# A change to a kernel

A Trainium2 kernel in raw Bass. Each change is traced through the code before it is run; then its result is given, and at the end why.

## The inputs

From the reference program:

~~~python
D_MODEL = 1024
BATCH = 1
SEQ = 512
DEPTH = 2
CHUNK = 64
N_META = 16
ROPE_THETA = 500000.0
ROPE_FRACTION = 4
NORM_EPS = 1e-6
HGRN_HEADS = 4
HGRN_HEAD_DIM = 128
HGRN_WIDTH = HGRN_HEADS * HGRN_HEAD_DIM
ATT_HEADS = 8
ATT_KV_HEADS = 2
ATT_HEAD_DIM = 64
ATT_GROUP = ATT_HEADS // ATT_KV_HEADS
ATT_WIDTH = ATT_HEADS * ATT_HEAD_DIM
ATT_KV_WIDTH = ATT_KV_HEADS * ATT_HEAD_DIM
IDX_HEADS = 8
IDX_HEAD_DIM = 32
TOPK_MAX = 256
Q_BLOCK = 128
N_BRANCHES = 2
N_GROUPS = 4
EXPERTS_PER_GROUP = 8
N_EXPERTS = N_GROUPS * EXPERTS_PER_GROUP
EXPERT_TOP_K = 2
EXPERT_FF = D_MODEL // 4
IN_SPLITS = (HGRN_WIDTH, HGRN_WIDTH, HGRN_WIDTH, HGRN_WIDTH,
             ATT_WIDTH, ATT_KV_WIDTH, ATT_KV_WIDTH,
             IDX_HEADS * IDX_HEAD_DIM, IDX_HEAD_DIM, IDX_HEADS,
             D_MODEL, D_MODEL)
IN_WIDTH = sum(IN_SPLITS)
kernel_name = "hybrid_hgrn2_dsa_hiermoe_streaming"
_drawn_inputs = setup_inputs
def setup_inputs(seed: int = 0) -> dict:
    key = jax.random.key(seed)
    ks = jax.random.split(key, 20)
    f32 = jnp.float32
    nrm = lambda k, shape, s: jax.random.normal(k, shape, f32) * s
    D = D_MODEL
    return {
        "x": nrm(ks[0], (BATCH, SEQ, D), 1.0),
        "meta_tokens": nrm(ks[1], (N_META, D), 1.0),
        "mix_norm_g": 1.0 + nrm(ks[2], (DEPTH, D), 0.02),
        "w_in": nrm(ks[3], (DEPTH, D, IN_WIDTH), D ** -0.5),
        "hgrn_lb_logits": nrm(ks[4], (DEPTH, HGRN_WIDTH), 0.5),
        "hgrn_norm_g": 1.0 + nrm(ks[5], (DEPTH, HGRN_WIDTH), 0.02),
        "idx_k_norm_g": 1.0 + nrm(ks[6], (DEPTH, IDX_HEAD_DIM), 0.02),
        "w_branch_hgrn": nrm(ks[7], (DEPTH, HGRN_WIDTH, D), HGRN_WIDTH ** -0.5),
        "w_branch_dsa": nrm(ks[8], (DEPTH, ATT_WIDTH, D), ATT_WIDTH ** -0.5),
        "w_out": nrm(ks[9], (DEPTH, D, D), D ** -0.5),
        "ffn_norm_g": 1.0 + nrm(ks[10], (DEPTH, D), 0.02),
        "router_group_w": nrm(ks[11], (DEPTH, D, N_GROUPS), D ** -0.5),
        "router_group_b": nrm(ks[12], (DEPTH, N_GROUPS), 0.01),
        "router_expert_w": nrm(ks[13], (DEPTH, D, N_EXPERTS), D ** -0.5),
        "router_expert_b": nrm(ks[14], (DEPTH, N_EXPERTS), 0.01),
        "w_expert_gate": nrm(ks[15], (DEPTH, N_EXPERTS, D, EXPERT_FF), D ** -0.5),
        "w_expert_up": nrm(ks[16], (DEPTH, N_EXPERTS, D, EXPERT_FF), D ** -0.5),
        "w_expert_down": nrm(ks[17], (DEPTH, N_EXPERTS, EXPERT_FF, D), EXPERT_FF ** -0.5),
        "final_norm_g": 1.0 + nrm(ks[18], (D,), 0.02),
    }
def setup_inputs(seed=0):
    import zlib
    import numpy as np
    out = dict(_drawn_inputs(seed))
    spreads = {}
    factors = {}
    for name, (base, spread) in spreads.items():
        noise = np.random.default_rng([zlib.crc32(name.encode()), seed]).standard_normal(out[name].shape)
        drawn = base * np.exp(spread * noise) if base else spread * noise
        out[name] = __import__('jax').numpy.asarray(drawn.astype(out[name].dtype))
    for name, factor in factors.items():
        out[name] = (out[name] * factor).astype(out[name].dtype)
    return out
~~~

## The kernel

This version passes the check below. Parts that the changes do not touch are left out, as marked.

~~~python
from contextlib import ExitStack
import concourse.bass as bass
from concourse import mybir
import numpy as np
F32 = mybir.dt.float32
F32R = mybir.dt.float32r
I32 = mybir.dt.int32
U8 = mybir.dt.uint8
ALU = mybir.AluOpType
ACT = mybir.ActivationFunctionType
AX = mybir.AxisListType.X
P = 128
D = 1024
KC = D // P
SEQ, NMETA = 512, 16
LT = SEQ + NMETA
DEPTH = 2
EPS = 1e-6
NT = 5
T0 = [0, 16, 144, 272, 400]
TS = [16, 128, 128, 128, 128]
W = [16, 144, 272, 400, 528]
TOPK = min(256, LT // 4)
HH, HD = 4, 128
AH, AD = 8, 64
IH, ID = 8, 32
NG, EPG = 4, 8
NE = NG * EPG
FF = D // 4
SLOTS = 64
XBLK = (2 * LT) // SLOTS
NBLK = NE + XBLK
# ... lines 33 to 43 stand in the diff
for _c, _q in UNITS:
    _e = "v" if _c in VSPLIT else "p"
    LOW[_c, _q] = ("low_" + _e, 1 + len([u for u in LOW.values() if u[0] == "low_" + _e]))
HIGH_AFTER = {**{("hi", q): ("k2", NT - 1) for q in range(4)}, **{("hf", q): ("hi", NT - 1) for q in range(4)},
              **{("hq", q): ("hf", q) for q in range(4)}, **{("ga0", q): ("hq", q) for q in range(4)},
              **{("ga1", q): ("ga", q) for q in range(4)}, **{("gb1", q): ("ga", 4 + q) for q in range(4)},
              **{("hg", q): ("gb", 4 + q) for q in range(4)}, **{("gb0", q): ("hg", q) for q in range(4)},
              **{("wo0", q): ("gb", q) for q in range(4)},
              **{("wb", q): ("qk", NT - 1, AH - 1) for q in range(4)},
              **{("wo1", q): ("wb", 7) for q in range(4)}}
# ... lines 54 to 56 left out
HP = HH // 2
STEPS = HP * (LEVELS - 1)
# ... lines 59 to 80 left out
def output_order():
    done = []
    for half, i in [(0, 0), (0, 1), (0, 2), (0, 3), (1, 0), (1, 1), (1, 2), (1, 3), (0, 4), (1, 4)]:
# ... lines 84 to 86 left out
        done.append((half, i))
        k = len(done) - 2
# ... lines 89 to 93 left out
def plan_jobs():
    jobs, last = [], {}
    def add(*names):
# ... lines 97 to 106 stand in the diff
    for c in ("hf", "hq"):
        last[c] = add(*[(c, j) for j in range(HH)])
    add(*GATES[0:8])
# ... lines 110 to 133 left out
        last[c] = jobs.index(key)
# ... lines 135 to 143 left out
PER = dict(
    pe_done=NJ, dve=DVE_OPS, act=ACT_OPS, ss_ready=0, rms_ready=2 * NT, xn_ready=2 * NT, ksq_ready=1,
    kn_ready=1, rope_i=1, rope_a=1, gs0=48, gs1=48, gs2=32, gs3=64, ga_in0=64, ga_in1=64, gb_in=16, rs_ready=1, e_ready=HH, lnf_ready=HH, k_ready=HH, hk_ready=HH, f_done=HH, rel_used=32, d_ready=STEPS + HP, ex_ready=STEPS + 2 * HP, qe_ready=STEPS,
    qb_ready=HP, kw_ready=HP, sq_ready=HH, ya_ready=1, mx_ready=40, p_ready=40, pn_ready=40, pt_used=20, mg_ready=8,
    xw0=48, xw1=32, rt_ready=2, rt_exp=2, c_ready=1, ab_ready=1, idx_ready=1, base_ready=1, sct_ready=1, xg_clear=1, am2_ready=1,
    g_load=32, par_load=48, lb_ready=1, lb_ln=1, xg0=16 * NE // 2, xg1=16 * NE // 2, t_done=NE, x_ready=NE, g_done=NE,
# ... lines 150 to 189 left out
        np.broadcast_to(np.arange(64.0), (P, 64)), np.broadcast_to(np.arange(NBLK, dtype=float), (P, NBLK)),
        np.broadcast_to(np.arange(NE, dtype=float), (P, NE)),
# ... lines 192 to 199 left out
def program(nc, a, out):
    _, sizes, _ = shape_constants()
    with ExitStack() as ctx:
        start = {}
        def sb(name, shape, dt=F32):
            start[name] = -(-nc.sbuf_base // 32) * 32
            return ctx.enter_context(nc.sbuf_tensor(name, shape, dt))
# ... lines 207 to 213 stand in the diff
        gu_ring = sb("gu_ring", [P, 2, 4096])
        dn_ring = sb("dn_ring", [P, 2, 2048])
        r1 = sb("r1", [P, 3 * 2560])
        pr = sb("pr", [P, 4224])
        r2 = sb("r2", [P, 3168 + 1584 + 2560])
        AT = sb("AT", [P, HH, NT, P])
        sc = sb("sc", [P, NT, 4 + LT])
        vA = sb("vA", [P, NT, 2 * AD])
        S0 = sb("S", [P, HH, HD])
        diag = S0[:, :, :].rearrange("p h (j t) -> p h j t", t=BLK)
        ptb = sb("ptb", [P, 2, 1024])
        consts = sb("tables", [P, sum(sizes)])
        lvm = sb("masks_u8", [P, INNER, BLK], U8)
        small = sb("small", [P, 1300])
        qtok = r1[:, 0:NT * 1064].rearrange("p (i n) -> p i n", i=NT)
        hq, hk, hb = (r1[:, n * 2560:n * 2560 + HH * LT].rearrange("p (h t) -> p h t", h=HH) for n in range(3))
# ... lines 230 to 242 left out
        k3f = pr[:, 2048:2048 + LT]
# ... lines 244 to 254 left out
        gu_low = [rounded(f"gate_up_low{u}", "gu_ring", 4096 * u, 4096) for u in range(2)]
# ... lines 256 to 265 left out
        gB = ptb[:, 0, :]
        rel = ptb[:, :, 0:LT]
        S = [S0, ptb[:, 1, 0:HH * HD].rearrange("p (h e) -> p h e", h=HH)]
# ... lines 269 to 273 left out
        ident, ones, tri, rope_a, rope_i, io64, ioblk, ioe, descg, desce, kthr, tokid, halfid, reset = (
# ... lines 275 to 278 left out
        def tiny(n):
            at_[0] += n
            return small[:, at_[0] - n:at_[0]]
        ss, rms, rstd = tiny(NT), tiny(NT), tiny(NT)
        kss, krms = tiny(NT), tiny(NT)
        ik_g = tiny(ID)
        iw = tiny(NT * IH).rearrange("p (i h) -> p i h", i=NT)
        hn_g = tiny(HH)
        lb, lb1, lom, llb, lbz = tiny(HH), tiny(HH), tiny(HH), tiny(HH), tiny(HH)
# ... lines 288 to 294 stand in the diff
        wcomb = tiny(2 * NT).rearrange("p (a i) -> p a i", a=2)
        early, late = [0], [6400]
        def rte(n):
            early[0] += n
            return r1[:, early[0] - n:early[0]]
        def rtl(n):
            late[0] += n
            assert late[0] <= 7312, late
            return r2[:, late[0] - n:late[0]]
# ... lines 304 to 326 left out
        lbl = sb("lbl", [P, 2, HH])
        counters = sb("counters", [P, 2, P], F32R)
# ... lines 329 to 336 left out
        sga = [r2[:, 4224:4224 + LT], r1[:, 6784:6784 + LT]]
        gate_ring = r2[:, 3168:3168 + 3 * LT].rearrange("p (u t) -> p u t", u=3)
        def gate_row(n):
            return gate_ring[:, n % 3, :] if n < 8 else sgb[:, n - 4, :] if n < SLOT3 else osq[:, n - SLOT3, :]
        Csr = rounded("chosen_r", "r1", rt_cs, NT * NE).rearrange("p (i n) -> p i n", i=NT)
        Bmr = rounded("block_r", "ptb", 0, 2 * NT * NBLK).rearrange("p (a n) -> p a n", n=NBLK)
        Amr = rounded("slot_r", "ptb", 512, 2 * NT * P).rearrange("p (a n) -> p a n", n=P)
        xh = rounded("x_high", "xnT", 0, KC * LT).rearrange("p (c t) -> p c t", c=KC)
        xl = rounded("x_low", "resid", 0, KC * LT).rearrange("p (c t) -> p c t", c=KC)
# ... lines 346 to 359 stand in the diff
        ps = ctx.enter_context(nc.psum_tensor("ps", [P, 4096], F32))
        def slab(n):
            return ps[:, (n % 4) * 1024:(n % 4 + 1) * 1024]
        def halves(u):
            return slab(3)[:, u * 512:u * 512 + FF].rearrange("p (j s) -> p j s", j=2)
        def job_slab(job):
            return slab(JOBS[job])
        def wide(job):
            first = 512 - LT // 2 if job[0] not in ("ix", "qk") or W[job[1]] == LT else 0
            return job_slab(job)[:, first:first + LT]
# ... lines 370 to 374 left out
        yrow = nc.dram_tensor("yrow", (2 * LT * 2, D // 2), F32, kind="Internal").ap()
        def bc(ap, axis, n):
# ... lines 377 to 379 left out
            return ap.broadcast_to(shape)
        xslices = [(0, 0, NMETA, "meta", 0)] + [(i, 0, TS[i], "x", T0[i] - NMETA) for i in range(1, NT)]
        block = ctx.enter_context(nc.Block())
        def settle(eng):
# ... lines 384 to 395 stand in the diff
                    return sem[name], L * PER[name] + (START.get(name, 0) + k)
                def rows(name, per, r):
# ... lines 398 to 405 stand in the diff
                    settle(sp)
                    if name in ("wa", "wb"):
                        w = a["w_branch_hgrn" if name == "wa" else "w_branch_dsa"]
                        sp.dma_start(slot.rearrange("p (c n) -> p c n", c=4),
                                     w[bass.ds(L * 512, 512), :].rearrange("(c p) n -> p c n", p=P)).then_inc(
                                         sem[f"gu{n % 2}"], 16)
                    elif name[:2] == "wo":
                        c0 = 512 * int(name[2])
                        sp.dma_start(slot.rearrange("p (c n) -> p c n", c=8),
                                     a["w_out"][bass.ds(L * D, D), c0:c0 + 512].rearrange("(c p) n -> p c n", p=P)).then_inc(
                                         sem[f"gu{n % 2}"], 16)
                    else:
                        c0, nn = {"k3": (C_IK, 40), "k2": (C_AK, 512), "k1": (C_AQ, 512), "hi": (C_HI, 512),
                                  "hf": (C_HF, 512), "hq": (C_HQ, 512), "hg": (C_HG, 512), "ga0": (C_GA, 512),
                                  "ga1": (C_GA + 512, 512), "gb0": (C_GB, 512), "gb1": (C_GB + 512, 512)}[name]
                        sp.dma_start(slot[:, 0:8 * nn].rearrange("p (c n) -> p c n", c=8),
                                     a["w_in"][bass.ds(l * D, D), c0:c0 + nn].rearrange("(p c) n -> p c n", p=P)).then_inc(
                                         sem[f"gu{n % 2}"], 16)
                def load_gate_up(e, b):
                    for m, name in enumerate(("w_expert_gate", "w_expert_up")):
                        sp.dma_start(wgu[b][:, m, :, :],
                                     a[name][bass.ds((L * NE + e) * D, D), :].rearrange("(p c) f -> p c f", p=P)).then_inc(
                                         sem[f"wg{b}"], 16)
                def load_down(e, b):
                    for j in range(2):
# ... lines 431 to 436 stand in the diff
                            sp.wait_ge(*at("cb_done", 2 * (i + 1) - 2 * NT))
                            settle(sp)
                            sp.dma_start(hrow[T0[i]:T0[i] + TS[i], :], h[0:TS[i], i, :]).then_inc(sem["h_out"], 16)
                    if name == "wb":
# ... lines 441 to 447 left out
                    if name == "wo0":
# ... lines 449 to 452 left out
                        sp.wait_ge(*at("pe_done", JOBS[("pv", NT - 1, 1)] + 1))
                        settle(sp)
# ... lines 455 to 461 stand in the diff
                            sem["rw_load"], 16)
                        sp.wait_ge(*at("h_out", 16 * NT))
# ... lines 464 to 467 left out
                sp.wait_ge(*at("pe_done", LAST["wb"] + 1))
# ... lines 469 to 471 left out
                sp.wait_ge(*at("pe_done", LAST["wo0"] + 1))
# ... lines 473 to 475 left out
                sp.wait_ge(*at("pe_done", LAST["wo1"] + 1))
# ... lines 477 to 492 left out
                def load(e, b, down_too=True):
# ... lines 494 to 496 left out
                    if down_too:
                        sp.wait_ge(*at("d_done", e - RING))
# ... lines 499 to 507 left out
                sp.wait_ge(*at("d_done", NE - RING - 1))
# ... lines 509 to 516 left out
                sp.wait_ge(*at("d_done", NE - 4))
# ... lines 518 to 522 left out
                sp.wait_ge(sem["ov_yd"], L * (16 * XBLK) + 16 * XBLK)
# ... lines 524 to 529 left out
            for i in range(1, NT):
                sp.wait_ge(sem["fin_y"], i + 1)
                sp.dma_start(out[T0[i] - NMETA:T0[i] - NMETA + TS[i], :], h[:, i, :]).then_inc(sem["out_done"], 16)
            sp.wait_ge(sem["out_done"], 16 * (NT - 1))
        @block.tensor
        def _(pe):
            mm, tr = nc.tensor.matmul, nc.tensor.transpose
            pe.wait_ge(sem["const_load"], 48)
            pe.wait_ge(sem["init"], INITS)
            for L in range(DEPTH):
                def at(name, k):
                    return sem[name], L * PER[name] + (START.get(name, 0) + k)
# ... lines 542 to 545 left out
                def freed(job):
                    pe.wait_ge(*at(f"free{JOBS[job] % 4}", JOBS[job] // 4 + 1))
# ... lines 548 to 551 left out
                def norm_transposes(job, k0, i):
# ... lines 553 to 555 left out
                    for c in range(KC):
                        last = tr(s[:, c * P:c * P + TS[i]], xn[0:TS[i], i % 2, c:D:KC], ident[0:TS[i], 0:TS[i]])
# ... lines 558 to 560 left out
                def token_major(name, n, x_low, job, tiles=range(NT), by_row=False):
                    low_parts(name, 3)
                    _, wh, wl = parts(name)
# ... lines 564 to 569 stand in the diff
                                    for r in range(0, P, BLK):
                                        last = mm(s[r:r + TS[0], 0:P], x0[:, c, :], w[:, c, 4 * r:4 * r + P].bitcast(F32),
                                                  start=c == 0 and m == 0, stop=c == KC - 1 and m == 1, tile_position=(0, r))
                            last.then_inc(sem["pe_done"], 1)
                            continue
                        for c in range(KC):
                            if by_row:
                                pe.wait_ge(*at("ml_ready", c + 1))
                                settle(pe)
                            for k, (x, w) in enumerate(((xh, wh), (xh, wl), (x_low, wh))):
                                last = mm(s[0:TS[i], 0:n], x[:, c, T0[i]:T0[i] + TS[i]], w[:, c, :],
                                          start=c == 0 and k == 0, stop=c == KC - 1 and k == 2)
                        last.then_inc(sem["pe_done"], 1)
# ... lines 583 to 589 left out
                def project(name, key, j0, n, q0=0):
                    _, wh, wl = parts(name)
                    for j in range(q0, q0 + n):
# ... lines 593 to 595 left out
                        o = wide((key, j0 + j - q0))[0:40 if name == "k3" else P]
                        for lo, hi in ((0, LT // 2), (LT // 2, LT)):
                            for c in range(KC):
                                for k, (w, x) in enumerate(((wh, xh), (wh, xl), (wl, xh))):
                                    last = mm(o[:, lo:hi], w[:, c, quarter(name, j)], x[:, c, lo:hi],
                                              start=c == 0 and k == 0, stop=c == KC - 1 and k == 2)
# ... lines 602 to 610 stand in the diff
                settle(pe)
# ... lines 612 to 618 stand in the diff
                    settle(pe)
                    n = TS[i]
                    idn = ident[0:n, 0:n]
                    tr(s[:, 0:n], qtok[0:n, i, 768:896], idn)
                    tr(s[:, 128:128 + n], qtok[0:n, i, 896:1024], idn)
# ... lines 624 to 857 left out
                def down(e, u, b, use):
# ... lines 859 to 866 left out
                    last.then_inc(sem["d_done"], 1)
# ... lines 868 to 894 left out
                with pe.If(n_over > 0):
                    with pe.Fori(0, XBLK) as x:
                        def ov(name, k=1):
                            return sem[name], (L * XBLK + x) * OV[name] + k * OV[name]
# ... lines 899 to 922 left out
                        pe.sem_inc(sem[name], XBLK)
        @block.vector
# ... lines 925 to 945 stand in the diff
                    dve.wait_ge(sem[f"yg{2 * i + c}"], 16 * (l + 1))
                    if c:
# ... lines 948 to 950 left out
            for L in range(DEPTH):
                n_ = [0]
                def at(name, k):
                    return sem[name], L * PER[name] + (START.get(name, 0) + k)
# ... lines 955 to 962 left out
                def done(job):
                    dve.wait_ge(*at("pe_done", JOBS[job] + 1))
                def free(job):
                    return sem[f"free{JOBS[job] % 4}"], 1
                def freed(job):
                    dve.wait_ge(*at(f"free{JOBS[job] % 4}", JOBS[job] // 4 + 1))
                def low_part(name, q):
                    dve.wait_ge(*at("part_high", UNITS[name, q] + 1))
                    w, high, low = parts(name)
                    cols = quarter(name, q)
                    tt(low[:, :, cols], w[:, :, cols], high[:, :, cols].bitcast(F32), ALU.subtract).then_inc(sem["low_v"], 1)
                def norm_row(k0, i):
                    dve.wait_ge(*at("rms_ready", k0 + i + 1))
                    dve.wait_ge(*at("g_load", 16 * (1 + (k0 > 0))))
                    link(V.reciprocal(rstd[:, i:i + 1], rms[:, i:i + 1]))
                    n = TS[i]
                    if i >= 2:
                        done(("xt2" if k0 else "xt", i - 2))
                        if k0:
# ... lines 982 to 996 stand in the diff
                            combine(L - 1, i + 1)
                        norm_row(0, i)
# ... lines 999 to 1002 left out
                for i in range(NT):
                    dve.wait_ge(*at("xh_ready", i + 1))
# ... lines 1005 to 1010 stand in the diff
                ts(lom, lom, 1e-37, None, ALU.max).then_inc(sem["lb_ready"], 1)
                link(ts(lbz, lb, 1e-18, NEG, ALU.is_lt, ALU.mult))
                dve.wait_ge(*at("lb_ln", 1))
                link(tt(llb, llb, lbz, ALU.add))
                ik = qtok[:, :, 1024:1056]
                freed(("k3t", 0))
                ikq = rt[:, 0:NT * ID].rearrange("p (i d) -> p i d", i=NT)
                link(tt(ikq, ik, ik, ALU.mult))
                V.tensor_reduce(kss, ikq, AX, ALU.add).then_inc(sem["ksq_ready"], 1)
                ts(iw, qtok[:, :, 1056:1064], IH ** -0.5 * ID ** -0.5, None, ALU.mult)
                dve.wait_ge(*at("ksq_ready", 1))
# ... lines 1022 to 1033 left out
                dve.wait_ge(*at("kn_ready", 1))
# ... lines 1035 to 1043 left out
                V.tensor_copy(kdup[:, :, 1, :, :], bc(qtok[:, :, 512 + AD:512 + 2 * AD], 2, 2)).then_inc(sem["rope_a"], 1)
# ... lines 1045 to 1050 left out
                def gate_out(j):
# ... lines 1052 to 1055 left out
                    stt(l1, em, lom[:, j:j + 1], l1, ALU.add, ALU.subtract).then_inc(sem["k_ready"], 1)
# ... lines 1057 to 1077 left out
                def differences(m):
# ... lines 1079 to 1085 left out
                    tt(e[:, :, :, 0, :], mid, b[:, :, :, 0, :], ALU.subtract).then_inc(sem["d_ready"], 1)
# ... lines 1087 to 1207 left out
                def score_max(m):
# ... lines 1209 to 1214 left out
                    V.tensor_tensor_reduce(out=pb[0:n, hd, 0:W[i]], in0=wide(("qk", i, hd))[0:n, 0:W[i]], in1=sc[0:n, i, 4:4 + W[i]],
                                           scale=1.0, scalar=SCALAR_MIN, op0=ALU.add, op1=ALU.max,
# ... lines 1217 to 1365 left out
                def product(e, u):
                    dve.wait_ge(*at("si_done", e + 1))
                    dve.wait_ge(*at("d_done", e - 1))
# ... lines 1369 to 1381 left out
                with dve.If(n_over > 0):
                    with dve.Fori(0, XBLK) as x:
                        dve.wait_ge(sem["ov_si"], L * XBLK + x + 1)
# ... lines 1385 to 1389 left out
            dve.wait_ge(sem["fin_g"], 16)
            for i in range(NT):
# ... lines 1392 to 1394 left out
                dve.wait_ge(sem["fin_rms"], i + 1)
                V.reciprocal(rstd[:, i:i + 1], rms[:, i:i + 1]).then_inc(sem["fin_r"], 1)
                dve.wait_ge(sem["fin_r"], i + 1)
                stt(h[0:n, i, :], h[0:n, i, :], rstd[0:n, i:i + 1], gB[0:n, :], ALU.mult, ALU.mult).then_inc(sem["fin_y"], 1)
# ... lines 1399 to 1410 stand in the diff
                    return sem[name], L * PER[name] + (START.get(name, 0) + k)
                def link(ins):
# ... lines 1413 to 1415 left out
                def done(job):
                    act.wait_ge(*at("pe_done", JOBS[job] + 1))
                def free(job):
                    return sem[f"free{JOBS[job] % 4}"], 1
                def freed(job):
                    act.wait_ge(*at(f"free{JOBS[job] % 4}", JOBS[job] // 4 + 1))
                def load_scale(weight):
                    act.dma_start(gB, a[weight][bass.ds(L, 1), :].broadcast_to([P, D])).then_inc(sem["g_load"], 16)
                def row_rms(i):
                    n = TS[i]
                    link(A(pr[0:n, 2048:3072], h[0:n, i, :], ACT.Square, accum_out=ss[0:n, i:i + 1]))
                    A(rms[:, i:i + 1], ss[:, i:i + 1], ACT.Sqrt, scale=1.0 / D, bias=eps_t).then_inc(sem["rms_ready"], 1)
                def first_rows(to, job):
                    for q in range(4):
                        last = A(to[:, q * P:(q + 1) * P], job_slab(job)[BLK * q:BLK * q + NMETA, 0:P], ACT.Copy)
                    last.then_inc(*free(job))
                def high_part(name, q):
                    n = CHUNKS.index(name)
                    act.wait_ge(*at(f"gu{n % 2}", 16 * (n // 2 + 1)))
                    if (name, q) in HIGH_AFTER:
                        done(HIGH_AFTER[name, q])
                    settle(act)
# ... lines 1438 to 1483 stand in the diff
                    if m >= 2:
                        act.wait_ge(*at("rel_used", m - 1))
                    A(rel[0:TS[i], m % 2, 0:W[i]], wide(("ix", i, hd))[0:TS[i], 0:W[i]], ACT.Relu).then_inc(*free(("ix", i, hd)))
                for i in range(NT):
                    done(("it", i))
                    A(ixT[:, :, T0[i]:T0[i] + TS[i]], job_slab(("it", i))[:, 0:384].rearrange("p (c t) -> p c t", c=3)[:, :, 0:TS[i]],
                      ACT.Copy).then_inc(*free(("it", i)))
                for kind, i, hd in index_order():
                    if kind == "hi":
# ... lines 1493 to 1495 left out
                        else:
                            A(vH[0:TS[i], i, :], job_slab(("hi", i))[0:TS[i], 0:512], ACT.Copy).then_inc(*free(("hi", i)))
                    elif kind == "at":
                        done(("at", i))
                        A(aqk[:, :, T0[i]:T0[i] + TS[i]], job_slab(("at", i))[:, 0:768].rearrange("p (c t) -> p c t", c=6)[:, :, 0:TS[i]],
                          ACT.Copy).then_inc(*free(("at", i)))
# ... lines 1502 to 1505 left out
                def gate_out(n):
# ... lines 1507 to 1511 left out
                    A(gate_row(n), wide((name, c)), ACT.Sigmoid).then_inc(*free((name, c)))
# ... lines 1513 to 1517 left out
                def log_gates(j):
# ... lines 1519 to 1524 left out
                    A(e, e, ACT.Ln, bias=one_t, scale=lb[:, j:j + 1]).then_inc(sem["lnf_ready"], 1)
                def key_rows(j):
                    act.wait_ge(*at("k_ready", j + 1))
                    A(hk[:, j, :], fb[:, 3, j % 2, :], ACT.Exp).then_inc(sem["hk_ready"], 1)
                freed(("at", NT - 1))
                settle(act)
                for j in range(HH):
                    done(("hf", j))
                    A(hb[:, j, :], wide(("hf", j)), ACT.Copy, scale=-1.0).then_inc(*free(("hf", j)))
# ... lines 1534 to 1539 left out
                for j in range(HH):
                    done(("hq", j))
                    A(hq[:, j, :], wide(("hq", j)), ACT.Copy).then_inc(*free(("hq", j)))
# ... lines 1543 to 1553 left out
                def level_exp(m):
                    act.wait_ge(*at("d_ready", m + 1))
                    e = decay[:, m % 4, :, T0[first_tile(m % 7 + 1)]:]
                    A(e, e, ACT.Exp).then_inc(sem["ex_ready"], 1)
# ... lines 1558 to 1639 left out
                for c in range(2, 4):
                    A(yh[:, c, :], ybT[:, c, :], ACT.Copy).then_inc(sem["yh_ready"], 1)
                for c in range(8):
# ... lines 1643 to 1645 left out
                    A(xh[:, c, :], mrg[:, c, :], ACT.Copy).then_inc(sem["mh_ready"], 1)
# ... lines 1647 to 1649 left out
                for job in output_order():
# ... lines 1651 to 1655 left out
                    elif job[0] == "xt2":
# ... lines 1657 to 1659 left out
                        A(xnT[:, :, T0[i]:T0[i] + TS[i]], job_slab(("xt2", i)).rearrange("p (c t) -> p c t", c=KC)[:, :, 0:TS[i]],
                          ACT.Copy).then_inc(*free(("xt2", i)))
                act.wait_ge(*at("rt_ready", 1))
                A(ge, ge, ACT.Exp).then_inc(sem["rt_exp"], 1)
                act.wait_ge(*at("rt_ready", 2))
                A(ed, dd, ACT.Exp).then_inc(sem["rt_exp"], 1)
                def gate_up_out(e, u):
                    act.wait_ge(*at("g_done", e + 1))
                    act.wait_ge(*at("ft_done", e - 1))
                    A(guo[:, u, :], slab(1)[:, u * 512:u * 512 + FF], ACT.Copy).then_inc(sem["ge_done"], 1)
# ... lines 1670 to 1673 left out
                def rows_out(e, u, first=False):
                    act.wait_ge(*at("d_done", e + 1))
                    if not first:
                        act.wait_ge(*at(f"yd{u}", (e - u) * 8))
                    A(ysb[:, u, :], slab(2)[:, u * 512:(u + 1) * 512], ACT.Copy).then_inc(sem["y_done"], 1)
# ... lines 1679 to 1694 left out
                with act.If(n_over > 0):
                    with act.Fori(0, XBLK) as x:
                        def ov(name):
                            return sem[name], (L * XBLK + x) * OV[name] + OV[name]
                        act.wait_ge(*ov("ov_t"))
                        A(xgT.rearrange("p c s -> p (c s)"), slab(0)[:, 0:512], ACT.Copy).then_inc(sem["ov_xt"], 1)
# ... lines 1701 to 1703 left out
                        A(yov, slab(2)[:, 0:512], ACT.Copy).then_inc(sem["ov_y"], 1)
# ... lines 1705 to 1708 left out
            act.wait_ge(sem["d_done"], DEPTH * PER["d_done"] + START["d_done"])
            act.dma_start(gB, a["final_norm_g"].broadcast_to([P, D])).then_inc(sem["fin_g"], 16)
            for i in range(NT):
                n = TS[i]
                act.wait_ge(sem["cb_done"], (DEPTH - 1) * PER["cb_done"] + START["cb_done"] + 2 * (i + 1))
                A(pr[0:n, 2048:3072], h[0:n, i, :], ACT.Square, accum_out=ss[0:n, i:i + 1]).then_inc(sem["fin_ss"], 1)
                act.wait_ge(sem["fin_ss"], i + 1)
                A(rms[:, i:i + 1], ss[:, i:i + 1], ACT.Sqrt, scale=1.0 / D, bias=eps_t).then_inc(sem["fin_rms"], 1)
# ... lines 1717 to 1726 stand in the diff
                    return sem[name], L * PER[name] + (START.get(name, 0) + k)
                def low_part(name, q):
                    pool.wait_ge(*at("part_high", UNITS[name, q] + 1))
                    w, high, low = parts(name)
                    cols = quarter(name, q)
                    G.tensor_tensor(low[:, :, cols], w[:, :, cols], high[:, :, cols].bitcast(F32), ALU.subtract).then_inc(
                        sem["low_p"], 1)
                for name in SPLIT[:SPLIT.index("gb1")]:
# ... lines 1735 to 1737 left out
                    if name == "k2":
                        pool.wait_ge(*at("cb_done", 0))
                        settle(pool)
                        G.memset(r1[:, 0:NT * 1064], 0.0).then_inc(sem["r1_clear"], 1)
                        G.memset(AT[:, :, :, :], 0.0)
                        G.memset(S0[:, :, :], 0.0).then_inc(sem["at_clear"], 1)
# ... lines 1744 to 1748 left out
                for hd in range(HH):
                    pool.wait_ge(*at(*freed_at(("ot", NT - 1))))
                    q_ = hq[:, hd, :]
                    G.tensor_tensor(osq[:, hd, :], q_, q_, ALU.mult).then_inc(sem["sq_ready"], 1)
                for q in range(2, 4):
                    low_part("gb0", q)
                for q in range(4):
                    if q in (1, 2):
                        for c in ((0, 1) if q == 1 else (2, 3)):
                            pool.wait_ge(*at("yh_ready", c + 1))
                            G.tensor_tensor(yl[:, c, :], ybT[:, c, :], yh[:, c, :].bitcast(F32), ALU.subtract).then_inc(sem["yl_ready"], 1)
# ... lines 1760 to 1762 left out
                G.memset(xg[0:SLOTS, :, :], 0.0).then_inc(sem["xg_clear"], 1)
# ... lines 1764 to 1790 left out
                with pool.If(n_over > 0):
                    pool.wait_ge(*at("d_done", NE))
                    settle(pool)
                    with pool.Fori(0, XBLK) as x:
                        def ov(name, k=0):
                            return sem[name], (L * XBLK + x) * OV[name] + OV[name]
                        ex = pool.value_load(xei[0:1, bass.ds(x, 1)], min_val=0, max_val=NE - 1)
                        for m, name in enumerate(("w_expert_gate", "w_expert_up")):
                            pool.dma_start(ovw[:, m * 2048:(m + 1) * 2048],
                                           a[name][bass.ds((L * NE + ex) * D, D), :].rearrange("(p c) f -> p (c f)", p=P)).then_inc(sem["ov_w"], 16)
                        pool.dma_start(ovw[:, 4096:6144].rearrange("p (j n) -> p j n", j=2),
                                       a["w_expert_down"][bass.ds((L * NE + ex) * FF, FF), :].rearrange("(j p) n -> p j n", p=P)).then_inc(
                                           sem["ov_w"], 16)
                        G.tensor_copy(stage[:, 0:1], idx[:, bass.ds(x + NE, 1)]).then_inc(sem["ov_stg"], 1)
                        G.tensor_copy(stage_out[:, 0:1], sct[:, bass.ds(x + NE, 1)]).then_inc(sem["ov_stg"], 1)
# ... lines 1806 to 1817 left out
def kernel(x, meta_tokens, mix_norm_g, w_in, hgrn_lb_logits, hgrn_norm_g, idx_k_norm_g, w_branch_hgrn,
# ... lines 1819 to 1823 left out
    arrays = dict(
# ... lines 1825 to 1827 left out
        hgrn_norm_g=hgrn_norm_g.reshape(DEPTH, HH, P).transpose(0, 2, 1).reshape(DEPTH * P, HH), idx_k_norm_g=idx_k_norm_g,
        w_branch_hgrn=w_branch_hgrn.reshape(-1, D), w_branch_dsa=w_branch_dsa.reshape(-1, D), w_out=w_out.reshape(-1, D),
        ffn_norm_g=ffn_norm_g, router_w=np.concatenate([router_group_w, router_expert_w], -1).reshape(DEPTH * D, NG + NE),
        router_b=np.concatenate([router_group_b, router_expert_b], -1),
# ... lines 1832 to 1840 left out
~~~

## The check

Each version is built for the chip and then run in the instruction-level simulator with its race detector on. The run must end, and the outputs must be finite and agree with the reference within bounds. A version can fail by a data race, a semaphore race, a deadlock, NaN or inf, wrong values, a read of memory that it has not written, or a refusal by the build. The simulator fills memory that was never written with NaN and refuses most reads of bytes that still belong to an earlier tile. The race detector takes semaphore waits and drains, with what follows from them, as order. Queue order serves between TensorE's matmuls and transposes, except in the row-tile case below; on another engine it does not order a compute instruction's write after an earlier compute instruction's read, whatever the distance. It also counts as data races, when nothing orders them, two engines on one PSUM bank and 32-partition quadrant, reads included; two matmuls from different row tiles of one tiling mode into one bank and quadrant; and two Pool instructions in which different Q7 cores both read or both write the same 16 partitions, the cores being counted from each operand's start partition. A wait on an engine's compute instruction covers its earlier compute instructions. Most reads of SBUF or PSUM bytes last written under another tensor's name are refused, padding included.

## Change 1, to the kernel above

~~~diff
--- before.py
+++ after.py
@@ -33,11 +33,11 @@
 KMAX = LT // SLOTS
 REPL, HIDDEN, SENT, NEG = -3e38, -2e38, 3e38, -1e30
 SCALAR_MIN = -3e38
-INITS = 12
+INITS = 9
 FAR = float(2 ** 20)
 C_HQ, C_HF, C_HI, C_HG, C_AQ, C_AK, C_IK, C_GA, C_GB = 0, 512, 1024, 1536, 2048, 2560, 3072, 3112, 4136
 CHUNKS = ["k3", "k2", "k1", "hi", "hf", "hq", "ga0", "ga1", "gb1", "hg", "gb0", "wa", "wb", "wo0", "wo1"]
-SPLIT = ["k3", "k2", "k1", "hi", "hf", "hq", "ga0", "ga1", "gb1", "hg", "gb0", "wb", "wo0", "wo1"]
+SPLIT = ["k2", "k3", "k1", "hi", "hf", "hq", "ga0", "ga1", "gb1", "hg", "gb0", "wb", "wo0", "wo1"]
 UNITS = {u: n for n, u in enumerate((c, q) for c in SPLIT for q in range(1 if c == "k3" else 4))}
 VSPLIT = ("k3", "k2", "hf", "wo0", "wo1")
 LOW = {}
@@ -97,10 +97,10 @@
         jobs.extend(names)
         return len(jobs) - 1
     add(*[("xt", i) for i in range(NT)])
+    last["k2"] = add(*[("k2", i) for i in range(NT)])
     last["k3"] = add(("k3", 0))
-    last["k2"] = add(*[("k2", i) for i in range(NT)])
-    add(("k3t", 0))
-    last["k1"] = add(*[("k1", i) for i in range(NT)])
+    add(("k1", 0), ("k3t", 0))
+    last["k1"] = add(*[("k1", i) for i in range(1, NT)])
     add(*[("it", i) for i in range(NT)])
     for kind, m, n in index_order():
         add((kind, m, n) if kind == "ix" else (kind, m))
@@ -207,7 +207,7 @@
         def rounded(name, over, first, n):
             return nc.alloc_sbuf_tensor_at(name, [P, n], F32R, offset=start[over] + 4 * first)[:, :]
         sem = {n: ctx.enter_context(nc.semaphore(n)) for n in PER}
-        for n in ("const_load", "x_load", "init", "lbe", "out_done", "fin_ss", "fin_g", "fin_rms", "fin_r", "fin_y", "settled"):
+        for n in ("const_load", "x_load", "init", "lbe", "out_done", "fin_ss", "fin_g", "fin_rms", "fin_r", "fin_y", "settled", "scratch_set"):
             sem[n] = ctx.enter_context(nc.semaphore(n))
         h = sb("resid", [P, NT, D])
         xnT = sb("xnT", [P, KC, LT])
@@ -288,7 +288,7 @@
         top8 = tiny(4 * 8).rearrange("p (i k) -> p i k", i=4)
         mx, nmx, psum_, pinv = tiny(8), tiny(8), tiny(8), tiny(8)
         rb = tiny(36)
-        eps_t = tiny(1)
+        eps_t = sb("eps", [P, 1])[:, :]
         one_t = tiny(1)
         rw = tiny(KC * 36).rearrange("p (c n) -> p c n", c=KC)
         lg = tiny(NT * 36).rearrange("p (i n) -> p i n", i=NT)
@@ -346,14 +346,15 @@
         yh = rounded("y_dsa_high", "sc", 0, 4 * LT).rearrange("p (c t) -> p c t", c=4)
         yl = rounded("y_dsa_low", "r2", 4752, 4 * LT).rearrange("p (c t) -> p c t", c=4)
         ml = rounded("merged_low", "r1", 2560, KC * LT).rearrange("p (c t) -> p c t", c=KC)
-        high_k3 = rounded("k3_high", "gu_ring", 320, 320)
+        high_k3, low_k3 = (rounded(f"k3_{n}", "r2", 6400 + 320 * m, 320) for m, n in ((1, "high"), (0, "low")))
         high_a, high_b = rounded("chunk_high_a", "dn_ring", 0, 4096), rounded("chunk_high_b", "r2", 0, 4096)
         def first_tile(l):
             return int(2 ** l > TS[0])
         def parts(name):
             slot, nk, nn = CHUNKS.index(name) % 2, 4 if name == "wb" else KC, {"k3": 40, "wb": 1024}.get(name, 512)
             high = {"k3": high_k3, "k1": high_b, "wb": high_b, "wo1": high_b}.get(name, high_a)
-            return [x[:, 0:nk * nn].rearrange("p (c n) -> p c n", c=nk) for x in (gu_ring[:, slot, :], high, gu_low[slot])]
+            whole, low = (r2[:, 6400:6720], low_k3) if name == "k3" else (gu_ring[:, slot, :], gu_low[slot])
+            return [x[:, 0:nk * nn].rearrange("p (c n) -> p c n", c=nk) for x in (whole, high, low)]
         def quarter(name, q):
             n = {"k3": 40, "wb": 2 * P}.get(name, P)
             return slice(q * n, (q + 1) * n)
@@ -384,12 +385,12 @@
             eng.sem_inc(sem["settled"], 1)
         @block.sync
         def _(sp):
+            for i, r, n, src, s0 in xslices:
+                s = a["meta_tokens"] if src == "meta" else a["x"][s0:s0 + n, :]
+                sp.dma_start(h[r:r + n, i, :], s).then_inc(sem["x_load"], 16)
             sp.dma_start(consts[:, :], a["consts"]).then_inc(sem["const_load"], 16)
             sp.dma_start(dn_ring[:, 0, 0:INNER * BLK], a["level_masks"]).then_inc(sem["const_load"], 16)
             sp.dma_start(lbl[:, :, :].rearrange("p a h -> p (a h)"), a["hgrn_lb_logits"]).then_inc(sem["const_load"], 16)
-            for i, r, n, src, s0 in xslices:
-                s = a["meta_tokens"] if src == "meta" else a["x"][s0:s0 + n, :]
-                sp.dma_start(h[r:r + n, i, :], s).then_inc(sem["x_load"], 16)
             w_in = a["w_in"].rearrange("(l p c) n -> l p c n", l=DEPTH, p=P)
             for L in range(DEPTH):
                 def at(name, k):
@@ -398,8 +399,11 @@
                     w = a[name]
                     return w[bass.ds(L * per + r, P), :]
                 def load_chunk(n, name, l=L):
-                    slot = gu_ring[:, n % 2, :]
-                    if n >= 2:
+                    slot = r2[:, 6400:6720] if name == "k3" else gu_ring[:, n % 2, :]
+                    if n == 2:
+                        sp.wait_ge(*at("gu0", 16))
+                        settle(sp)
+                    elif n > 2:
                         sp.wait_ge(*at("pe_done", LAST[CHUNKS[n - 2]] + 1))
                     elif l > L:
                         sp.wait_ge(*at("g_done", NE - 4 if n else NE - 5))
@@ -431,6 +435,10 @@
                         sp.dma_start(wdn[b][j], a["w_expert_down"][bass.ds((L * NE + e) * FF + j * P, P), :]).then_inc(sem[f"wd{b}"], 16)
                 for n, name in enumerate(CHUNKS):
                     if name == "k1":
+                        if L > 0:
+                            sp.wait_ge(*at("d_done", 0))
+                            settle(sp)
+                            load_chunk(n, name)
                         sp.wait_ge(sem["x_load"], 16 * len(xslices))
                         settle(sp)
                         for i in range(NT):
@@ -455,7 +463,7 @@
                         sp.wait_ge(*at("gs3", 64))
                         settle(sp)
                         sp.dma_start(sgb[:, 0:4, :], gates[:, 8:12, :]).then_inc(sem["gb_in"], 16)
-                    if n >= 2 or L == 0:
+                    if L == 0 or n >= 2 and name != "k1":
                         load_chunk(n, name)
                     if name == "wo0":
                         sp.dma_start(rw, a["router_w"][bass.ds(L * D, D), :].rearrange("(p c) n -> p c n", p=P)).then_inc(
@@ -564,6 +572,9 @@
                     for i in tiles:
                         s = take((*job, i))
                         settle(pe)
+                        if name == "k2":
+                            freed(("xt", i))
+                            settle(pe)
                         if i == 0 and x_low is xl:
                             for c in range(KC):
                                 for m, w in enumerate((wh, wl)):
@@ -602,9 +613,9 @@
                         last.then_inc(sem["pe_done"], 1)
                 for i in range(NT):
                     norm_transposes("xt", 0, i)
-                freed(("xt", NT - 1))
+                token_major("k2", 512, xl, ("k2",))
                 project("k3", "k3", 0, 1)
-                token_major("k2", 512, xl, ("k2",))
+                token_major("k1", 512, xl, ("k1",), (0,))
                 s = take(("k3t", 0))
                 settle(pe)
                 freed(("k3", 0))
@@ -612,7 +623,7 @@
                 for i in range(NT):
                     last = tr(s[0:TS[i], i * 40:(i + 1) * 40], k3f[0:40, T0[i]:T0[i] + TS[i]], ident[0:40, 0:40])
                 last.then_inc(sem["pe_done"], 1)
-                token_major("k1", 512, xl, ("k1",))
+                token_major("k1", 512, xl, ("k1",), range(1, NT))
                 pe.wait_ge(*at("rope_i", 1))
                 for i in range(NT):
                     s = take(("it", i))
@@ -925,21 +936,15 @@
         def _(dve):
             V = nc.vector
             tt, ts, stt = V.tensor_tensor, V.tensor_scalar, V.scalar_tensor_tensor
+            V.memset(small[:, :], 1.0).then_inc(sem["scratch_set"], 1)
             V.memset(r1[:, 0:2560], 0.0).then_inc(sem["init"], 1)
-            V.memset(small[:, :], 1.0).then_inc(sem["init"], 1)
             V.memset(sc[:, :, :], 0.0).then_inc(sem["init"], 1)
             for name in START:
                 dve.sem_inc(sem[name], START[name])
             dve.wait_ge(sem["const_load"], 48)
             V.tensor_copy(lvm[:, :, :].rearrange("p l t -> p (l t)"), dn_ring[:, 0, 0:INNER * BLK]).then_inc(sem["init"], 1)
             dve.wait_ge(sem["init"], INITS)
-            V.memset(lb, 0.0).then_inc(sem["init"], 1)
-            tt(lb1, lbl[:, 0, :], lbl[:, 1, :], ALU.subtract).then_inc(sem["init"], 1)
-            dve.wait_ge(sem["lbe"], 1)
-            V.tensor_scalar_add(lb1, lb1, 1.0).then_inc(sem["init"], 1)
-            dve.wait_ge(sem["init"], INITS + 3)
-            V.reciprocal(lb1, lb1).then_inc(sem["init"], 1)
-            dve.wait_ge(sem["init"], INITS + 4)
+            dve.wait_ge(sem["scratch_set"], 3)
             def combine(l, i):
                 n = TS[i]
                 for c in range(2):
@@ -982,15 +987,13 @@
                             dve.wait_ge(*at(f"xw{i % 2}", 16 * (i // 2)))
                     stt(xn[0:n, i % 2, :], h[0:n, i, :], rstd[0:n, i:i + 1], gB[0:n, :], ALU.mult, ALU.mult).then_inc(
                         sem["xn_ready"], 1)
-                low_part("k3", 0)
                 if L == 0:
                     for i in range(NT):
                         norm_row(0, i)
-                        if i < 4:
-                            low_part("k2", i)
                 else:
                     for q in range(4):
                         low_part("k2", q)
+                    low_part("k3", 0)
                     combine(L - 1, 0)
                     for i in range(NT):
                         if i + 1 < NT:
@@ -1005,6 +1008,18 @@
                     cols = slice(T0[i], T0[i] + TS[i])
                     tt(xl[:, :, cols], job_slab(("xt", i)).rearrange("p (c t) -> p c t", c=KC)[:, :, 0:TS[i]],
                        xh[:, :, cols].bitcast(F32), ALU.subtract).then_inc(*free(("xt", i)))
+                    if L == 0 and i > 0:
+                        low_part("k2", i - 1)
+                if L == 0:
+                    low_part("k3", 0)
+                if L == 0:
+                    V.memset(lb, 0.0).then_inc(sem["init"], 1)
+                    tt(lb1, lbl[:, 0, :], lbl[:, 1, :], ALU.subtract).then_inc(sem["init"], 1)
+                    dve.wait_ge(sem["lbe"], 1)
+                    V.tensor_scalar_add(lb1, lb1, 1.0).then_inc(sem["init"], 1)
+                    dve.wait_ge(sem["init"], INITS + 3)
+                    V.reciprocal(lb1, lb1).then_inc(sem["init"], 1)
+                    dve.wait_ge(sem["init"], INITS + 4)
                 dve.wait_ge(*at("par_load", 48))
                 link(ts(llb, lb, 1e-18, None, ALU.max))
                 link(ts(lom, lb, -1.0, 1.0, ALU.mult, ALU.add))
@@ -1399,12 +1414,9 @@
         @block.scalar
         def _(act):
             A = nc.scalar.activation
-            act.wait_ge(sem["const_load"], 48)
-            for m, x in enumerate((tri, ones)):
-                A(counters[:, m, :], x, ACT.Copy).then_inc(sem["init"], 1)
-            act.wait_ge(sem["init"], INITS + 2)
-            A(lb1, lb1, ACT.Exp).then_inc(sem["lbe"], 1)
+            act.dma_start(gB, a["mix_norm_g"][0:1, :].broadcast_to([P, D])).then_inc(sem["g_load"], 16)
             act.wait_ge(sem["x_load"], 16 * len(xslices))
+            act.wait_ge(sem["scratch_set"], 3)
             for L in range(DEPTH):
                 n_ = [0]
                 def at(name, k):
@@ -1438,46 +1450,61 @@
                     w, high, _ = parts(name)
                     cols = quarter(name, q)
                     A(high[:, :, cols], w[:, :, cols], ACT.Copy).then_inc(sem["part_high"], 1)
+                def params():
+                    act.dma_start(ik_g, a["idx_k_norm_g"][bass.ds(L, 1), :].broadcast_to([P, ID])).then_inc(sem["par_load"], 16)
+                    act.dma_start(rb, a["router_b"][bass.ds(L, 1), :].broadcast_to([P, 36])).then_inc(sem["par_load"], 16)
+                    act.dma_start(hn_g, a["hgrn_norm_g"][bass.ds(L * P, P), :]).then_inc(sem["par_load"], 16)
                 act.wait_ge(*at("d_done", 0))
-                act.dma_start(ik_g, a["idx_k_norm_g"][bass.ds(L, 1), :].broadcast_to([P, ID])).then_inc(sem["par_load"], 16)
-                act.dma_start(rb, a["router_b"][bass.ds(L, 1), :].broadcast_to([P, 36])).then_inc(sem["par_load"], 16)
-                act.dma_start(hn_g, a["hgrn_norm_g"][bass.ds(L * P, P), :]).then_inc(sem["par_load"], 16)
-                for name, q in (("k3", 0), ("k2", 0), ("k2", 1), ("k2", 2), ("k2", 3)):
-                    high_part(name, q)
-                load_scale("mix_norm_g")
+                params()
+                if L > 0:
+                    load_scale("mix_norm_g")
+                    for q in range(4):
+                        high_part("k2", q)
+                    high_part("k3", 0)
                 for i in range(NT):
                     act.wait_ge(*at("cb_done", 2 * (i + 1) - 2 * NT))
                     row_rms(i)
+                    if L == 0 and i == 1:
+                        act.wait_ge(sem["const_load"], 48)
+                        for m, x in enumerate((tri, ones)):
+                            A(counters[:, m, :], x, ACT.Copy).then_inc(sem["init"], 1)
                 for i in range(NT):
+                    if L == 0 and i > 0:
+                        high_part("k2", i - 1)
                     done(("xt", i))
                     if i == 0:
                         A(x0[:, :, :], job_slab(("xt", 0)).rearrange("p (c t) -> p c t", c=KC)[:, :, 0:NMETA], ACT.Copy)
                     A(xh[:, :, T0[i]:T0[i] + TS[i]], job_slab(("xt", i)).rearrange("p (c t) -> p c t", c=KC)[:, :, 0:TS[i]],
                       ACT.Copy).then_inc(sem["xh_ready"], 1)
+                if L == 0:
+                    high_part("k3", 0)
+                    act.wait_ge(sem["init"], INITS + 2)
+                    A(lb1, lb1, ACT.Exp).then_inc(sem["lbe"], 1)
                 act.wait_ge(*at("lb_ready", 1))
                 A(lom, lom, ACT.Ln)
                 A(llb, llb, ACT.Ln).then_inc(sem["lb_ln"], 1)
-                for name, c0, n in (("k3", 1024, 40), ("k2", 512, 512), ("k1", 0, 512)):
-                    if name == "k3":
-                        done(("k3", 0))
-                        A(k3f[0:40, :], wide(("k3", 0))[0:40, :], ACT.Copy).then_inc(*free(("k3", 0)))
-                        act.wait_ge(*at("r1_clear", 1))
-                    for i in range(NT if name != "k3" else 0):
+                for q in range(4):
+                    high_part("k1", q)
+                act.wait_ge(*at("r1_clear", 1))
+                for name, c0, n in (("k2", 512, 512), ("k1", 0, 512)):
+                    for i in range(NT):
                         done((name, i))
                         if i == 0:
                             first_rows(qtok[0:NMETA, 0, c0:c0 + n], (name, 0))
                         else:
                             A(qtok[0:TS[i], i, c0:c0 + n], job_slab((name, i))[0:TS[i], 0:n], ACT.Copy).then_inc(*free((name, i)))
+                        if name == "k1" and i == 0:
+                            done(("k3t", 0))
+                            for t in range(NT):
+                                last = A(qtok[0:TS[t], t, 1024:1064], job_slab(("k3t", 0))[0:TS[t], t * 40:(t + 1) * 40], ACT.Copy)
+                            last.then_inc(*free(("k3t", 0)))
+                            act.wait_ge(*at("ksq_ready", 1))
+                            A(krms, kss, ACT.Sqrt, scale=1.0 / ID, bias=eps_t).then_inc(sem["kn_ready"], 1)
                     if name == "k2":
-                        done(("k3t", 0))
-                        for i in range(NT):
-                            last = A(qtok[0:TS[i], i, 1024:1064], job_slab(("k3t", 0))[0:TS[i], i * 40:(i + 1) * 40], ACT.Copy)
-                        last.then_inc(*free(("k3t", 0)))
-                        act.wait_ge(*at("ksq_ready", 1))
-                        A(krms, kss, ACT.Sqrt, scale=1.0 / ID, bias=eps_t).then_inc(sem["kn_ready"], 1)
-                    if name != "k1":
+                        done(("k3", 0))
+                        A(k3f[0:40, :], wide(("k3", 0))[0:40, :], ACT.Copy).then_inc(*free(("k3", 0)))
                         for q in range(4):
-                            high_part({"k3": "k1", "k2": "hi"}[name], q)
+                            high_part("hi", q)
                 def relu(i, hd):
                     m = (i - 1) * IH + hd
                     done(("ix", i, hd))
@@ -1717,10 +1744,10 @@
         @block.gpsimd
         def _(pool):
             G = nc.gpsimd
-            for r in (pr[:, :], ptb[:, :, :], AT[:, :, :, :], vA[:, :, :], S0[:, :, :]):
+            G.memset(eps_t, EPS).then_inc(sem["scratch_set"], 1)
+            G.memset(pr[:, :], 0.0).then_inc(sem["scratch_set"], 1)
+            for r in (ptb[:, 1, :], AT[:, :, :, :], vA[:, :, :], S0[:, :, :]):
                 G.memset(r, 0.0).then_inc(sem["init"], 1)
-            pool.wait_ge(sem["init"], INITS - 1)
-            G.memset(eps_t, EPS).then_inc(sem["init"], 1)
             pool.wait_ge(sem["x_load"], 16 * len(xslices))
             for L in range(DEPTH):
                 def at(name, k):
~~~

### Trace

1. Hunks in order.
- `INITS` 12→9; `SPLIT` puts k2 before k3 (renumbers `UNITS` and `LOW`).
- Job order: xt, k2, k3, k1 tile 0, k3t, k1 tiles 1 to 4.
- New semaphore `scratch_set`; `eps_t` leaves `small` for its own tensor `eps`.
- k3's chunk moves to r2[6400:6720], `k3_low` over it, `k3_high` at 6720..7040.
- SP: x loads before constants; k3 goes to r2; k1 waits `gu0` 16; in layer 1 k1 is loaded early, after `d_done`.
- PE: `freed(("xt", i))` per k2 tile; k1 split around k3t.
- DVE: `small` counted by `scratch_set`; low parts interleaved; lb setup moved into layer 0.
- ACT: gB load first, `counters` after row 1, high parts interleaved, new evacuation order.
- Pool: eps and pr under `scratch_set`; ptb half 1 only; the init wait removed.

2. Do the init counts agree? DVE: r1, sc, lvm = 3. ACT: two `counters` = 2. Pool: ptb half 1, AT, vA, S0 = 4. The sum is 9 = `INITS`. The lb block adds memset and subtract (11, what ACT awaits as `INITS + 2`), add (12), reciprocal (13). These match `INITS + 3` and `INITS + 4`. `scratch_set`: small, eps, pr = 3, awaited by ACT and DVE. Closed.

3. Can start-up lock? PE and DVE wait for init 9, which needs ACT's counters after `row_rms(1)`. ACT's rows need x_load, `scratch_set` 3, and the `START` increments, which DVE issues before its init wait. Nothing in that chain needs PE or the later DVE. Closed.

4. Is gB safe at the start? The DMA writes all of ptb[:, 0, :] on 128 partitions; Pool now clears only `ptb[:, 1, :]`. DVE reads after `g_load` 16. In layer 1 `load_scale` follows `d_done` 0 of that layer, hence the earlier layer's scale reads and block matmuls. The epilogue orders its own gB load by the same wait. One load per norm keeps `g_load` at 32 per layer.

5. Is pr or small touched before its clear? ACT's square into pr[2048:3072] and DVE's writes come after `scratch_set` 3. The parameter DMAs into `small` follow that wait too. `rms` reads `ss` on 128 partitions, filled with 1.0 first. `eps` is written by Pool before the Sqrt. The growth is one 32-byte slot, too small to matter.

6. Does Pool still follow DVE's clear of r1? The removed `pool.wait_ge(sem["init"], INITS - 1)` ordered `V.memset(r1[:, 0:2560])` before Pool's `G.memset(r1[:, 0:NT * 1064])`. What remains is `pool.wait_ge(*at("cb_done", 0))`, in layer 0 the value `START["cb_done"]`. Only `dve.sem_inc(sem[name], START[name])` can reach it, and that stands after all three DVE memsets. The check counts a wait on an engine's instruction as covering earlier ones. The Trainium skill's PSUM page warns that a sequencer-only increment is not a completion signal, so on the check's rule this holds, with less margin than before.

7. Does `high_part("k2", 0)` overwrite the mask bytes in dn_ring while DVE copies them? `high_a` starts at dn_ring 0, and `lvm` is copied from dn_ring[:, 0, ...]. Formerly ACT waited for init first. Now high part 0 comes at i = 1, after `done(("xt", 0))` at i = 0. PE reached that transpose only past init 9, which includes the lvm copy. The chain DVE → init → PE → `pe_done` → ACT orders it. Closed.

8. Numbering of high and low parts. `UNITS`: k2 0..3, k3 4, k1 5..8, hi 9.. ACT in layer 0: k2 q at i = 1..4, then k3, k1, hi; in layer 1: k2, k3, k1, hi. `low_v`: k2 1..4, k3 5; DVE follows this in both layers. In the middle trip i = 2, ACT posts part 2 before xh 2, and DVE waits xh 3 and then part 2. At the last, DVE's k3 low waits part 5, posted before ACT waits init 11. Pool's k1 numbers are unchanged. No cycle.

9. Jobs and slabs: xt 0..4, k2 5..9, k3 10, k1_0 11, k3t 12, k1_1..4 13..16.
- k2_4 (slab 1) needs k2_0's evacuation. ACT reaches it after `lb_ready`, k1's high parts and `r1_clear`, none of which needs k2_4.
- k3 needs k2_1; k1_0 needs k2_2; k3t needs k2_3 and `freed(("k3", 0))`, which ACT posts after the k2 loop.
- k1_3 needs k1_0, evacuated before ACT waits for k3t; k1_4 needs k3t.
- `ksq_ready` comes from DVE after k3t is freed.
There is no cycle. All five xt frees precede k2's last tile and so k3's reads of xl. `HIGH_AFTER` still holds hi behind k2_4, the last reader of `high_a`.

10. k1's load. In layer 0 slot 0 has no earlier occupant; `gu0` 16 separates the two loads' counts, and ACT waits 32. In layer 1 the early block loads it once, since the later condition excludes k1. `d_done` covers the experts' reads, and SP has passed `ov_yd`. `high_b` for k1 is written after ACT saw every `cb_done` and `lb_ready`. Whether the combine's gathered rows use gu_ring slot 0 stands in left-out lines.

11. k3 in r2. In place, `low` overwrites the chunk after ACT's high read (`part_high`), with identical patterns, as the gu_ring low parts do. `k3_high` and `k3_low` are both written under their names before PE reads them. 7040 is inside 7312. In layer 0 nothing printed writes 6400..7040 before the k3 projection; y_dsa_low (to 6864) comes later.

12. Is 6400 free when layer 1's chunk is prefetched? Its own wait is only `g_done` NE - 5 = 27, inherited from gu_ring, while `late = [6400]` starts the routing columns that `rtl` hands out there. If `idx` or `sct` sat in the first 320 columns, the last experts' scatters or the overflow loop would read them after this DMA starts. The `rtl` allocations are in left-out lines, so neither their place nor their lifetime can be read. This stays open as a possible data race.

13. Weighing. Counts, part order, slabs and start-up all close. The riskiest access that can be traced is the k2 high part over the mask bytes, closed by `done(("xt", 0))`. Two margins remain: Pool's r1 clear resting on a `START` increment, and k3's prefetch over the routing columns. No printed line shows either failing. The forecast is a pass, with a data race as the alternative.

Verdict before the run: it passes the check (chance of passing: 60 in 100).

### Result

The version failed with a data race.

~~~text
RaceCondition: Single-core race (core 0)
WRITE(r1) without proper synchronization with prior op WRITE(r1) which is DVE instruction #2, but this WRITE is only synchronized with DVE instructions through #0.
Prior Instruction I-10377 : DVE Memset out=[dt.float32@r1_set:[[7680, 128], [1, 2560]]] mode=Const constant=0  update:S[init]++1
Current Instruction I-15722 :  PL Memset out=[dt.float32@r1_set:[[7680, 128], [1, 5320]]] mode=Const constant=0  update:S[r1_clear]++1
~~~

## Trying a fix

Step 6 inspected this pair but wrongly passed it. The prior write is DVE's `V.memset(r1[:, 0:2560], 0.0)`, instruction #2, which increments `init`; the current write is Pool's memset over 5320 columns of r1, which increments `r1_clear`. They share columns 0 to 2559. Change 1 removed `pool.wait_ge(sem["init"], INITS - 1)`. Pool's remaining waits are `x_load`, posted by DMAs, and `cb_done` at its `START` value, posted by `dve.sem_inc`, a sequencer increment that carries no completion of a memset. Pool is therefore known to follow DVE only through #0. The repair can supply a wait on the memset's own increment. `init` has nine initial increments from several engines, so only the full `INITS` proves that DVE's is among them. One wait after Pool's own initial memsets supplies it.

~~~diff
--- before.py
+++ after.py
@@ -1749,4 +1749,5 @@
             for r in (ptb[:, 1, :], AT[:, :, :, :], vA[:, :, :], S0[:, :, :]):
                 G.memset(r, 0.0).then_inc(sem["init"], 1)
+            pool.wait_ge(sem["init"], INITS)
             pool.wait_ge(sem["x_load"], 16 * len(xslices))
             for L in range(DEPTH):
~~~

Nine `init` increments include DVE's r1 memset, so Pool's clear follows it. Pool posts its four before waiting, and ACT's two need only loads, `scratch_set` and row work, so no cycle forms. DVE's later increments follow its own wait for the same nine, so none races with the new wait. The remaining risk is step 12: k3's prefetch into r2 from 6400 may meet routing columns still in use, a fault this one could have hidden. Chance of passing: 66 in 100.

The patched version passed the check.

The run confirms that the patch cures the fault; it was not run on a chip. It is false that "only the full `INITS` proves" that the r1 memset's increment is among those counted: ACT and Pool post six, so a seventh is DVE's, whose first is the r1 memset's. A wait for seven would still be a semaphore race, since increments that it did not count, such as those of `lvm` and `counters`, are ordered neither after the wait nor after the ones counted. The full count therefore also puts Pool's r1 clear behind ACT's `row_rms(1)` and `counters` and DVE's `lvm` copy, an order that the r1 pair does not need. The forecast's "need only" omits the `START` increments behind ACT's waits on `d_done` and `cb_done`.

## Why change 1 failed

A bare increment runs on the sequencer and does not by itself signal that earlier engine work has completed; the Trainium skill's PSUM page states this for a nop. In the passing kernel, Pool's wait for 11 of 12 increments left out only its own `eps_t`, so it included the one attached to the r1 memset.

On a chip this pair looks harmless (not run): both write 0.0. ACT's later values in qtok follow PE's k2 jobs, and PE waits for `INITS`, hence for DVE's memset. Only the checker objects.

The trace in hindsight. Step 6 had the right pair, the deleted wait and the only remaining order, then closed it wrongly with "so on the check's rule this holds". The rule covers a wait on an engine's compute instruction; this increment stands by itself, attached to none. The page that the same step cited should have decided it. Step 13 carried the error on as a "margin" and as a pass.

In step 8, at i = 2, the xh increment that follows part 2 is the third, not "xh 2"; the order argued there still holds.

Step 12's open question about k3's prefetch over the routing columns did not come true: the patch leaves those lines alone and the patched version passed the check. The counts of step 2 stand.

To carry over. When a change removes a wait, check that each pair that it ordered, whose earlier access is a compute instruction's and that TensorE's queue order does not cover, is still ordered, directly or through other engines, by an explicit drain with what follows from it, or by a wait that needs an increment attached to that compute instruction or to a later one of the same engine. A bare `sem_inc` after a memset, with no wait that covers that memset and no drain between, does not order that memset's completion.
